# A change to a kernel

A Trainium2 kernel in raw Bass. Each change is traced through the code before it is run; then its result is given, and at the end why.

## The inputs

From the reference program:

~~~python
D_MODEL = 1024
BATCH = 1
SEQ = 256
DEPTH = 1
HEAD_DIM = 64
Q_BLOCK = 128
RMS_EPS = 1e-6
NEG_INF = -1e30
FORCE_SCORE = 1e9
N_BUCKETS = 32
BUCKET_EXACT = 16
BUCKET_MAX_DIST = 2048
A_HEADS = 4
A_CMP_LEN = 32
A_CMP_STRIDE = 16
A_PHI_HIDDEN = 128
A_SEL_BLOCK = 64
A_SEL_TOPK = 16
A_WINDOW = 512
B_GROUPS = ((128, 1), (512, 4), (2048, 16))
B_HEADS_PER_GROUP = 2
B_HEADS = B_HEADS_PER_GROUP * len(B_GROUPS)
C_HEADS = 4
D_HEADS = 4
D_Q_LORA = 256
D_KV_LORA = 128
D_NOPE = 64
D_ROPE = 32
D_VDIM = 64
ROPE_THETA = 10000.0
D_FF = 2816
FFN_CONV_WIDTH = 3
N_BRANCHES = 4
IN_SPLITS = (
    A_HEADS * HEAD_DIM,
    6 * HEAD_DIM,
    3 * A_HEADS,
    3 * B_HEADS * HEAD_DIM,
    3 * C_HEADS * HEAD_DIM,
    C_HEADS,
    D_Q_LORA,
    D_KV_LORA,
    D_ROPE,
)
D_IN = sum(IN_SPLITS)
A_OUT = A_HEADS * HEAD_DIM
B_OUT = B_HEADS_PER_GROUP * HEAD_DIM
C_OUT = C_HEADS * HEAD_DIM
D_OUT = D_HEADS * D_VDIM
DEPTH_2 = 2
CHUNK = 64
N_MEM = 256
EPS = 1e-6
IDX_HEADS = 8
def setup_inputs(seed=0):
    out = dict(first_inputs(seed))
    for name, value in second_inputs(seed + 1).items():
        if name != "x":
            out[name + "_2"] = value
    return out
def setup_inputs(seed=0):
    import zlib
    import numpy as np
    out = dict(_drawn_inputs(seed))
    spreads = {}
    factors = {'mla_q_norm': 3.219,
     'l0_ffn1_norm_2': 7.658,
     'l0_mix_norm_2': 3.895,
     'l0_a_q_norm_2': 8.0,
     'l0_a_k_norm_2': 8.0,
     'l0_idx_k_norm_2': 6.261,
     'l0_b_q_norm_2': 8.0,
     'l0_b_k_norm_2': 8.0,
     'l0_b_lq1_2': 8.0,
     'l0_b_lk1_2': 8.0,
     'l0_b_lq2_2': 21.416,
     'l0_b_subln_2': 8.0,
     'l0_mem_norm_2': 8.0,
     'l0_mem_src_norm_2': 8.0,
     'l0_mem_q_norm_2': 8.0,
     'l0_mem_k_norm_2': 8.0,
     'l0_ffn2_norm_2': 8.0,
     'l1_ffn1_norm_2': 8.0,
     'l1_mix_norm_2': 8.0,
     'l1_c_q_norm_2': 8.0,
     'l1_c_k_norm_2': 8.0,
     'l1_c_rel_bias_2': 4.272,
     'l1_mem_norm_2': 8.0,
     'l1_mem_src_norm_2': 8.0,
     'l1_mem_q_norm_2': 8.0,
     'l1_mem_k_norm_2': 8.0,
     'l1_ffn2_norm_2': 32.293,
     'l0_b_lk2_2': 8.0}
    for name, (base, spread) in spreads.items():
        noise = np.random.default_rng([zlib.crc32(name.encode()), seed]).standard_normal(out[name].shape)
        drawn = base * np.exp(spread * noise) if base else spread * noise
        out[name] = jnp.asarray(drawn.astype(out[name].dtype))
    for name, factor in factors.items():
        out[name] = (out[name] * factor).astype(out[name].dtype)
    return out
~~~

## The kernel

This version passes the check below. Parts that the changes do not touch are left out, as marked.

~~~python
import math
import numpy as np
import concourse.bass as bass
from concourse import mybir
F32 = mybir.dt.float32
F32R = mybir.dt.float32r
ACT = mybir.ActivationFunctionType
ALU = mybir.AluOpType
AX = mybir.AxisListType
P = 128
S = 256
NB = S // P
D = 1024
KT = D // P
DH = 64
FF = 2816
FT = FF // P
EPS = 1e-6
NEG = -1e30
TAKEN = -3e38
HALF = 512
# ... lines 22 to 38 left out
    def __init__(self, **widths):
        self.at, self.n = {}, 0
        for name, w in widths.items():
            self.at[name] = (self.n, w)
            self.n += w
# ... lines 44 to 61 left out
    end = np.arange(15) * 16 + 31
# ... lines 63 to 85 left out
    def __init__(self, first, count, width):
        self.first, self.count, self.width = first, count, width
        self.per = SLOT // width
        self.slots = -(-count // self.per)
# ... lines 90 to 104 left out
    a_q, kv, b, c = 0, 256, 652, 1804
    tiles = []
# ... lines 107 to 109 left out
    for base in (b, b + 384):
        for t in range(3):
            tiles += h64(base, 2 * t) + h64(base, 2 * t + 1)
    for base in (c, c + 256):
        for t in range(2):
            tiles += h64(base, 2 * t) + h64(base, 2 * t + 1)
    rows = (h64(kv, 3) + h64(kv, 5) + list(range(640, 652)) + list(range(b + 768, b + 1152))
            + list(range(c + 512, c + 768)) + list(range(2572, 2576)) + list(range(2576, 2992)))
# ... lines 118 to 135 left out
    out, first = {}, 0
# ... lines 137 to 141 left out
    plan, slots = stream_plan()
# ... lines 143 to 147 left out
    tiles, rows = first_in_columns()
# ... lines 149 to 208 left out
    first = [x[n][0] for n in ("norm_attn_pre", "norm_ffn_pre", "norm_attn_post", "norm_ffn_post")]
# ... lines 210 to 215 left out
NAMES = ["squares_ready", "sums_ready", "means_ready", "roots_ready", "rows_scaled", "tiles_turned",
         "turned_by_act", "turned_by_dve", "highs_ready", "banks_filled", "drained_by_act", "drained_by_dve",
         "gates_ready", "hidden_ready", "convolved", "scores_ready", "logits_ready", "probs_ready",
         "probs_turned", "probs_copied", "out_ready", "out_taken", "inputs_ready", "partial_ready",
         "act_step", "dve_step", "sum_step", "rows_turned", "high_turned", "low_turned", "norm_squares",
         "norm_means", "norm_roots", "inverse_ready", "wide_ready", "wide_turned", "row_ready", "scaled_ready"]
class Steps:
    def __init__(self, engine, sem):
        self.engine, self.sem, self.n = engine, sem, 0
# ... lines 225 to 228 left out
class Core:
    def __init__(self, nc, stream):
        self.nc = nc
        self.plan, self.slots = stream_plan()
# ... lines 233 to 252 left out
        turned = self.top
        self.t = t("t", [P, 23, S])
        self.oh = self.over("oh", [P, KT, S], F32R, turned)
        self.ol = self.over("ol", [P, KT, S], F32R, turned + KT * S * 4)
        xn = self.xn_at = self.top
        self.xn = t("xn", [P, NB, D])
# ... lines 259 to 266 left out
        self.bias = t("bias", [P, 16, S])
        self.gain = t("gain", [P, 2, D])
# ... lines 269 to 273 left out
        self.stat = t("stat", [P, 80])
# ... lines 275 to 278 left out
        self.ident = CONST(self.const, "ident")
        self.products = self.u[:, 1, 2600:3368].rearrange("p (b g h d) -> p b g h d", b=NB, g=3, h=2)
        self.bank = [nc.alloc_psum_tensor(f"bank{i}", [P, HALF], F32) for i in range(8)]
        sem = nc.alloc_semaphore
        self.slot_loaded = [sem(f"slot_loaded{i}") for i in range(RING)]
        self.high_split, self.low_split, self.slot_used = sem("high_split"), sem("low_split"), sem("slot_used")
# ... lines 285 to 288 left out
        self.loads = 0
# ... lines 290 to 297 left out
    def split_high(self, act, last):
        for n in range(self.act_next, min(last + LEAD, self.slots - 1) + 1):
            act.wait_ge(self.slot_loaded[n % RING], 16 * (n // RING + 1))
            act.activation(self.high[:, n % RING, :], self.raw[:, n % RING, :], ACT.Copy).then_inc(self.high_split, 1)
            self.act_next = n + 1
    def split_low(self, dve, last):
        for n in range(self.dve_next, min(last + LEAD, self.slots - 1) + 1):
            dve.wait_ge(self.high_split, n + 1)
            if n in self.unsplit:
                dve.drain().then_inc(self.low_split, 1)
                self.dve_next = n + 1
                continue
            dve.tensor_tensor(self.low[:, n % RING, :], self.raw[:, n % RING, :],
                              self.high[:, n % RING, :].bitcast(F32), ALU.subtract).then_inc(self.low_split, 1)
            self.dve_next = n + 1
# ... lines 313 to 315 left out
        at, r = m.offset(i), m.slot(i) % RING
        cut = slice(at, at + (width or m.width))
# ... lines 318 to 336 left out
    def __init__(self, core):
        self.core = core
    def tensor(self, pe, s):
        pass
    def scalar(self, act, s):
        pass
    def vector(self, dve, s):
        pass
# ... lines 345 to 347 left out
    def __init__(self, core, dram):
        super().__init__(core)
        self.dram = dram
        self.table = core.u[:, 0, 0:TABLE.n]
# ... lines 352 to 355 left out
    def tensor(self, pe, s):
        c = self.core
        pe.wait_ge(c.first_loaded, 16 * len(self.loads()))
        mm(pe, c.bank[0][0:10, 0:TOE], PARAM(c.param, "rel")[0:32], TABLE(self.table, "hot_rel")[0:32],
           True, True).then_inc(s["out_ready"], 1)
        mm(pe, c.bank[1][0:12, 0:TOE], PARAM(c.param, "t5")[0:32], TABLE(self.table, "hot_t5")[0:32],
           True, True).then_inc(s["out_ready"], 1)
    def scalar(self, act, s):
        self.core.split_high(act, 0)
    def vector(self, dve, s):
        c = self.core
        c.split_low(dve, 0)
        dve.wait_ge(s["out_ready"], 2)
        dve.tensor_tensor(c.small_rows[0:10, 0, :], c.bank[0][0:10, 0:TOE], TABLE(self.table, "rel_mask")[0:10],
                          ALU.add).then_inc(s["out_taken"], 1)
        dve.tensor_copy(c.small_rows[0:12, 1, :], c.bank[1][0:12, 0:TOE]).then_inc(s["out_taken"], 1)
class Loads:
    def __init__(self, *pairs):
        self.pairs = pairs
    def start(self, core, pool):
        for dst, src in self.pairs:
# ... lines 377 to 385 left out
class Turn(Stage):
    def __init__(self, core, batches, base=0):
        super().__init__(core)
        self.base, self.batches = base, []
# ... lines 390 to 411 left out
        for g, need, sources, width, kind, dst, gain in self.batches[n][1]:
# ... lines 413 to 425 left out
        for i, src, factor, at in segments:
# ... lines 427 to 435 left out
        for g, need, sources, width, kind, dst, gain in self.batches[n][1]:
# ... lines 437 to 446 left out
    def scale_rows(self, dve, s, n, step):
        c = self.core
        segments, _, cols = self.batches[n]
        for i, src, factor, at in segments:
# ... lines 451 to 456 left out
        for i, src, factor, at in segments:
            w, f2 = src.shape[2], factor * factor
            m = dve.tensor_scalar(c.stat[:, at], c.stat[:, at], 1.0 / (w * f2), EPS / f2, ALU.mult, ALU.add)
            if i == segments[-1][0]:
                m.then_inc(s["means_ready"], 1)
        if segments:
            dve.wait_ge(s["roots_ready"], self.roots[n])
            step(dve.reciprocal(c.stat[:, cols], c.stat[:, cols]))
        for i, src, factor, at in segments:
# ... lines 466 to 470 left out
            m.then_inc(s["rows_scaled"], 1)
    def copy_low(self, dve, s, n):
        for g, need, sources, width, kind, dst, gain in self.batches[n][1]:
            if "dve" not in self.by[g]:
                continue
            ps = self.bank(g)[0:width, 0:len(sources) * P].rearrange("p (n q) -> p n q", q=P)
# ... lines 477 to 489 left out
    def tensor(self, pe, s):
        for n in range(len(self.batches)):
            self.turn_rows(pe, s, n)
    def scalar(self, act, s):
        for n in range(len(self.batches)):
            self.square_rows(act, s, n)
            self.copy_high(act, s, n)
    def vector(self, dve, s):
        step = Steps(dve, s["dve_step"])
        for n in range(len(self.batches)):
# ... lines 500 to 514 stand in the diff
                last = pe.transpose(self.bank(k)[:, b * P:(b + 1) * P], self.rows[:, b, k * P:(k + 1) * P],
                                    self.core.ident)
            last.then_inc(s["rows_turned"], 1)
    def arrive(self, pe, s, k):
        pe.wait_ge(s["low_turned"], k + 1)
    def row(self, pe, s):
        if not self.norm:
            return
        c = self.core
        pe.wait_ge(s["low_turned"], self.tiles)
        pe.wait_ge(s["wide_ready"], 1)
# ... lines 526 to 534 stand in the diff
        if not self.norm:
            return
        for b in range(NB):
            act.activation(c.xn[:, b, :], self.rows[:, b, :], ACT.Square, accum_out=c.inv[:, b:b + 1])\
# ... lines 539 to 547 stand in the diff
                i = dve.tensor_tensor(low, self.bank(k), high, ALU.subtract)
            else:
                i = dve.scalar_tensor_tensor(low, self.bank(k), self.gain[:, k:k + 1], high, ALU.mult, ALU.subtract)
            i.then_inc(s["low_turned"], 1)
# ... lines 552 to 554 left out
        dve.tensor_scalar(c.inv[:, 0:2], c.inv[:, 0:2], 1.0 / D, EPS, ALU.mult, ALU.add).then_inc(s["norm_means"], 1)
        dve.wait_ge(s["norm_roots"], 1)
        dve.reciprocal(c.inv[:, 2:4], c.inv[:, 0:2]).then_inc(s["inverse_ready"], 1)
        dve.wait_ge(s["inverse_ready"], 1)
        dve.tensor_scalar(c.inv[:, 4:6], c.inv[:, 2:4], factor, None, ALU.mult).then_inc(s["scaled_ready"], 1)
# ... lines 560 to 567 left out
class ProjectTurned(Stage):
    def __init__(self, core, name, tiles, source, dram, loads):
        super().__init__(core)
        self.dram = dram
        self.m, self.tiles, self.source, self.loads = core.plan[name], tiles, source, loads
        self.last = [(t + 1) * KT - 1 for t in range(tiles)]
        self.others = [sum(not self.m.ends_slot(i) for i in self.last[:t + 1]) for t in range(tiles)]
    def gpsimd(self, pool, s):
        c = self.core
        for rows, n, heads in (("rel_rows", 0, 10), ("t5_rows", 1, 12)):
# ... lines 578 to 596 left out
    def scalar(self, act, s):
        self.source.scalar(act, s)
        self.core.split_high(act, self.m.slot(self.last[-1]))
    def vector(self, dve, s):
        c = self.core
        self.source.vector(dve, s, row=True)
        for t in range(self.tiles):
            c.split_low(dve, self.m.slot(self.last[t]))
            if t == 0:
                self.source.take_row(dve, s)
            c.wait_output(dve, self.m, self.last[t], s, self.others[t])
# ... lines 608 to 621 stand in the diff
    def rows_there(self, engine, s, n):
        engine.wait_ge(s["drained_by_act"], n + 1)
        engine.wait_ge(s["drained_by_dve"], n + 1)
    def tensor(self, pe, s):
# ... lines 626 to 629 left out
        for n, (m, i0, kts, width, dst) in enumerate(self.jobs):
            if n >= 2:
                self.rows_there(pe, s, n - 2)
            for j, k in enumerate(kts):
# ... lines 634 to 636 left out
                for b in range(NB):
                    cut = slice(b * P, (b + 1) * P)
# ... lines 639 to 650 left out
    def scalar(self, act, s):
# ... lines 652 to 655 left out
        for n, (m, i0, kts, width, dst) in enumerate(self.jobs):
            c.split_high(act, m.slot(i0 + len(kts) - 1))
            c.wait_output(act, m, i0 + len(kts) - 1, s, self.others[n])
            act.activation(dst[0], c.bank[2 * (n % 2)][:, 0:width], ACT.Copy,
                           scale=c.inv[:, 2:3] if self.scale else 1.0).then_inc(s["drained_by_act"], 1)
# ... lines 661 to 668 left out
        step = Steps(dve, s["dve_step"])
        if self.source:
            self.source.vector(dve, s)
        for n, (m, i0, kts, width, dst) in enumerate(self.jobs):
# ... lines 673 to 686 left out
class Residual(Stage):
    def __init__(self, core, name, x, kts, factor=1.0, gain=None, loads=None, source=None):
        super().__init__(core)
        self.source = source
        self.m, self.x, self.kts, self.factor, self.gain, self.loads = core.plan[name], x, kts, factor, gain, loads
# ... lines 692 to 695 left out
    def tensor(self, pe, s):
# ... lines 697 to 700 left out
        for k in range(self.kts):
            self.input_wait(pe, s, k)
            for half in range(2):
                i = 2 * k + half
                w = c.piece(pe, m, i)
                for b in range(NB):
                    cut = slice(b * P, (b + 1) * P)
# ... lines 708 to 710 left out
    def row_factor(self, b):
        return self.factor
# ... lines 713 to 715 left out
    def scalar(self, act, s):
        c = self.core
        if self.source:
            self.source.scalar(act, s)
# ... lines 720 to 725 stand in the diff
                act.activation(c.square[:, b, half * HALF:(half + 1) * HALF], c.bank[4 + 2 * b + half][:, :], ACT.Square,
                               accum_out=c.stat[:, 2 * b + half:2 * b + half + 1]).then_inc(s["squares_ready"], 1)
        act.wait_ge(s["means_ready"], 1)
        act.activation(c.stat[:, 4:6], c.stat[:, 4:6], ACT.Sqrt).then_inc(s["roots_ready"], 1)
    def vector(self, dve, s):
        c = self.core
        if self.source:
            self.source.vector(dve, s)
# ... lines 734 to 757 stand in the diff
        self.up, self.conv, self.rows = core.plan[up], conv, source
        work = core.square[:, :, :].rearrange("p a b -> p (a b)")
        part = lambda at, n, w: work[:, at:at + n * w].rearrange("p (n w) -> p n w", n=n)
        self.product = part(0, 2, S)
        self.silu = part(2 * S, 3, S)
        self.mixed = part(2 * S, 3, HALF)
        self.scaled_in = part(2 * S + 3 * HALF, 2, HALF)
    def row_factor(self, b):
        return self.core.inv[:, 4 + b:5 + b]
    def tensor(self, pe, s):
        c = self.core
        self.rows.tensor(pe, s)
        for f in range(FT):
            if f == 1:
                self.rows.row(pe, s)
            if f >= 4:
                pe.wait_ge(s["partial_ready" if self.conv else "gates_ready"], f - 3)
# ... lines 775 to 785 left out
    def scalar(self, act, s):
# ... lines 787 to 789 left out
        bias = PARAM(c.param, "conv_b")
        late = 1 if self.conv else 0
        c.split_high(act, self.up.first)
        for step in range(FT + 1 + late):
            if step < FT:
                c.split_high(act, self.up.first + step + 1)
            if step < FT and self.conv:
                f = step
                act.wait_ge(s["partial_ready"], f + 1)
                if f >= 3:
                    act.wait_ge(s["gates_ready"], f - 2)
# ... lines 801 to 815 left out
    def vector(self, dve, s):
        c = self.core
        self.rows.vector(dve, s, self.factor, row=True)
        w = PARAM(c.param, "conv_w").rearrange("p (j f) -> p j f", j=3)
        taps, late = 0, 1 if self.conv else 0
        row = c.inv_row[:, :]
        c.split_low(dve, self.up.first)
        for step in range(FT + 2 + late):
            if step < FT:
# ... lines 825 to 837 left out
                else:
                    if f >= 3:
                        dve.wait_ge(s["gates_ready"], f - 2)
                    dve.tensor_tensor(self.silu[:, f % 3, :], ps[:, 0:S], row, ALU.mult).then_inc(s["convolved"], 1)
# ... lines 842 to 856 left out
            if 0 <= step - late - 1 < FT:
                f = step - late - 1
                dve.wait_ge(s["inputs_ready"], f + 1)
# ... lines 860 to 863 left out
                dve.tensor_tensor(self.product[:, f % 2, :], gate, value, ALU.mult).then_inc(s["gates_ready"], 1)
# ... lines 865 to 869 left out
            if step < FT:
                c.split_low(dve, self.up.first + step + 1)
# ... lines 872 to 883 stand in the diff
                    i = half * KT + k
                    w = c.piece(pe, gate, i)
                    for b in range(NB):
                        cut = slice(b * P, (b + 1) * P)
                        last = mm3(pe, c.bank[2 * half + b][:, :], (c.xh[:, k, cut], c.xl[:, k, cut]), w,
                                   k == 0, k == KT - 1)
# ... lines 890 to 895 stand in the diff
                    w = c.piece(pe, branch, i)
                    for b in range(NB):
                        cut = slice(b * P, (b + 1) * P)
                        last = mm3(pe, c.bank[4 + 2 * half + b][:, :], (c.oh[:, k, cut], c.ol[:, k, cut]), w,
                                   j == 0, j == len(kts) - 1)
                    c.release(last, branch, i)
    def scalar(self, act, s):
        c = self.core
# ... lines 904 to 910 stand in the diff
                for b in range(NB):
                    q = 2 * half + b
                    if n:
                        act.wait_ge(s["out_taken"], 4 * (n - 1) + q + 1)
                    act.activation(c.square[:, q // 2, (q % 2) * HALF:(q % 2 + 1) * HALF], c.bank[q][:, :],
                                   ACT.Sigmoid, scale=c.inv[:, 2 + b:3 + b]).then_inc(s["gates_ready"], 1)
    def vector(self, dve, s):
        c = self.core
        step = Steps(dve, s["dve_step"])
# ... lines 920 to 926 stand in the diff
                for b in range(NB):
                    q = 2 * half + b
                    dve.wait_ge(s["gates_ready"], 4 * n + q + 1)
                    g = c.square[:, q // 2, (q % 2) * HALF:(q % 2 + 1) * HALF]
                    out = c.xn[:, b, half * HALF:(half + 1) * HALF]
                    if n == 0:
                        dve.tensor_tensor(out, g, c.bank[4 + q][:, :], ALU.mult).then_inc(s["out_taken"], 1)
                    else:
                        dve.wait_ge(s["out_taken"], 4 * n + q)
                        step(dve.tensor_tensor(c.square[:, 2, 0:HALF], g, c.bank[4 + q][:, :], ALU.mult))
                        dve.tensor_tensor(out, out, c.square[:, 2, 0:HALF], ALU.add).then_inc(s["out_taken"], 1)
class Unit:
    def __init__(self, q, k, v, parts, scale, dv, finish, cols, bias=None, minus=False, extra=None):
        self.q, self.k, self.v, self.parts, self.scale, self.dv = q, k, v, parts, scale, dv
        self.finish, self.cols, self.bias, self.minus, self.extra = finish, cols, bias, minus, extra
        self.n, self.nk = len(q), sum(parts)
class Attention(Stage):
    def __init__(self, core, units, select=None, loads=None):
        super().__init__(core)
        self.units, self.select, self.loads = units, select, loads
# ... lines 947 to 953 left out
        bank = self.core.bank[self.SCORE_BANKS[i % 3]]
        return bank[:, :].rearrange("p (n k) -> p n k", n=2)[:, 0:u.n, 0:u.nk]
    def tensor(self, pe, s):
        c, units = self.core, self.units
        def score(i):
            u = units[i]
            if i >= 3:
                pe.wait_ge(s["logits_ready" if units[i - 3].bias is not None else "probs_ready"], i - 2)
            ps = self.scores(i)
# ... lines 963 to 1022 left out
    def vector(self, dve, s):
        c, units = self.core, self.units
        step = Steps(dve, s["dve_step"])
# ... lines 1026 to 1041 left out
        def finish(i):
# ... lines 1043 to 1046 left out
            ps = c.bank[4 + i % 2][:, 0:u.n * u.dv].rearrange("p (n d) -> p n d", n=u.n)
            u.finish(dve, step, u, ps).then_inc(s["out_taken"], 1)
# ... lines 1049 to 1057 left out
def scaled(core, dst, factor=None, add=False):
    def finish(dve, step, u, ps):
# ... lines 1060 to 1065 left out
        for j in range(u.n):
            col = u.cols.start + j * (u.cols.step or 1)
            last = dve.scalar_tensor_tensor(dst[:, j, :], ps[:, j, :], core.rden[:, col:col + 1], dst[:, j, :],
# ... lines 1069 to 1073 left out
class Compress(Stage):
    def __init__(self, core):
# ... lines 1076 to 1084 left out
        self.t1 = free[:, 576:584].rearrange("p (b h) -> p b h", b=NB)
        self.t2 = free[:, 592:600].rearrange("p (b h) -> p b h", b=NB)
        self.cq = free[:, 608:616].rearrange("p (b h) -> p b h", b=NB)
# ... lines 1088 to 1101 stand in the diff
        mm(pe, c.bank[2][:, 4:8], ones, self.lf[:, 0, :], True, False)
        mm(pe, c.bank[2][:, 4:8], upto, self.lf[:, 1, :], False, True).then_inc(s["scores_ready"], 1)
        for h in range(4):
            ps = c.bank[3 + h // 2][:, (h % 2) * S:(h % 2 + 1) * S]
            mm(pe, ps[:, 0:P], self.spread[:, 0, h, :], upto, True, True)
# ... lines 1107 to 1118 stand in the diff
        step(act.activation(self.t2, self.t2, ACT.Exp, scale=-1.0))
        act.activation(self.t2, self.t2, ACT.Ln, bias=1.0).then_inc(s["means_ready"], 1)
# ... lines 1121 to 1126 stand in the diff
    def vector(self, dve, s):
        c = self.core
        step = Steps(dve, s["dve_step"])
        step(dve.memset(c.xn[:, 1, :], 0.0))
        for rows, at in ((slice(0, DH), 0), (slice(DH, P), 16)):
            tok = c.t[rows, 4, :].rearrange("p (c l) -> p l c", l=16)
            pos = PARAM(c.param, "cmp_pos")[rows]
            for part in range(2):
                cut = slice(16 * part, 16 * part + 16)
                last = dve.tensor_tensor(self.x[rows, cut, at:at + 15], tok[:, :, part:part + 15],
                                         pos[:, cut].unsqueeze(2).to_broadcast([DH, 16, 15]), ALU.add)
        last.then_inc(s["inputs_ready"], 1)
        bias = PARAM(c.param, "f_bias")
# ... lines 1140 to 1146 stand in the diff
           .then_inc(s["partial_ready"], 1)
        dve.wait_ge(s["roots_ready"], 1)
        gates = self.gates.rearrange("p b (h r) -> p b h r", r=3)
        for b in range(NB):
            dve.tensor_scalar(self.cmp_gates[:, b, :], gates[:, b, :, 0], CONST(c.const, "cmp_valid")[:, b:b + 1],
                              None, ALU.mult)
        dve.wait_ge(s["scores_ready"], 2)
        step(dve.tensor_copy(self.cq, c.bank[2][:, 0:8].rearrange("p (b h) -> p b h", b=NB)))
# ... lines 1155 to 1170 stand in the diff
        step = Steps(dve, s["dve_step"])
        for b in range(NB):
# ... lines 1173 to 1176 left out
            kv = self.kv(b).rearrange("p (h d) -> p h d", h=4)
            rope = self.rope(b).unsqueeze(1)
            for n, x in ((4, q[:, :, DH:96]), (1, rope)):
# ... lines 1180 to 1182 left out
                dve.tensor_tensor(t[:, 0], x1, w(cos), ALU.mult)
                dve.tensor_tensor(t[:, 1], x2, w(sin), ALU.mult)
                dve.tensor_tensor(t[:, 2], x2, w(cos), ALU.mult)
                step(dve.tensor_tensor(t[:, 3], x1, w(sin), ALU.mult))
# ... lines 1187 to 1193 stand in the diff
        c = core
        cut = slice(base, base + 12)
        shape = lambda a: a.rearrange("p (b g h) -> p b g h", b=NB, g=3)
        self.nm, self.den = shape(c.nmax[:, cut]), shape(c.den[:, cut])
        self.e = shape(c.rden[:, cut])
        self.m = c.stat[:, 0:4].rearrange("p (b h) -> p b h", b=NB)
        self.sum = c.stat[:, 4:8].rearrange("p (b h) -> p b h", b=NB)
        self.products = kept_products
        self.t = c.square[:, 0, 0:768].rearrange("p (b g h d) -> p b g h d", b=NB, g=3, h=2)
    def scalar(self, act, s):
        act.wait_ge(s["inputs_ready"], 1)
        for b in range(NB):
            last = act.activation(self.e[:, b], self.e[:, b], ACT.Exp)
        last.then_inc(s["probs_ready"], 1)
    def vector(self, dve, s):
        step = Steps(dve, s["dve_step"])
# ... lines 1210 to 1212 left out
        for g in range(3):
            last = dve.tensor_tensor(e[:, :, g], m, nm[:, :, g], ALU.subtract)
        last.then_inc(s["inputs_ready"], 1)
# ... lines 1216 to 1222 left out
        for g in range(3):
            last = dve.tensor_tensor(e[:, :, g], e[:, :, g], total, ALU.mult)
        step(last)
        for b in range(NB):
            x = self.products[:, b].rearrange("p g h d -> p (g h) d")
            w = e[:, b].rearrange("p g h -> p (g h)").unsqueeze(2).to_broadcast([P, 6, DH])
            last = dve.tensor_tensor(self.t[:, b].rearrange("p g h d -> p (g h) d"), x, w, ALU.mult)
# ... lines 1230 to 1235 left out
    def __init__(self, core, q, k, weights):
        super().__init__(core)
        self.q, self.k, self.weights = q, k, weights
        c = core
        self.relu = c.square[:, 0, :].rearrange("p (n j k) -> p n j k", n=2, j=2)
        self.score = c.xn[:, 1, 0:HALF].rearrange("p (b k) -> p b k", b=NB)
        self.best = c.xn[:, 1, HALF:HALF + 16].rearrange("p (b k) -> p b k", b=NB)
        self.w = c.square[:, 2, 0:16].rearrange("p (b h) -> p b h", b=NB)
        self.units = [(b, pair) for b in range(NB) for pair in ((0, 2), (1, 3), (4, 6), (5, 7))]
    def tensor(self, pe, s):
        c = self.core
        for i, (b, pair) in enumerate(self.units):
            nk = (b + 1) * P
            if i >= 2:
                pe.wait_ge(s["probs_ready"], i - 1)
            for j, h in enumerate(pair):
                last = mm(pe, c.bank[i % 2][:, j * S:j * S + nk], self.q(h)[:, b * P:(b + 1) * P],
                          self.k(h)[:, 0:nk], True, True)
            last.then_inc(s["scores_ready"], 1)
    def scalar(self, act, s):
        c = self.core
        for i, (b, pair) in enumerate(self.units):
            nk = (b + 1) * P
            act.wait_ge(s["scores_ready"], i + 1)
            if i >= 2:
                act.wait_ge(s["out_taken"], i - 1)
            ps = c.bank[i % 2][:, :].rearrange("p (j k) -> p j k", j=2)[:, :, 0:nk]
            act.activation(self.relu[:, i % 2, :, 0:nk], ps, ACT.Relu, scale=DH ** -0.5)\
               .then_inc(s["probs_ready"], 1)
    def vector(self, dve, s):
        c = self.core
        step = Steps(dve, s["dve_step"])
# ... lines 1268 to 1295 left out
class Lambda(Stage):
    def vector(self, dve, s):
        c = self.core
        step = Steps(dve, s["dve_step"])
        lam = PARAM(c.param, "lam").rearrange("p (n d) -> p n d", n=4)
        for n in range(2):
            step(dve.tensor_tensor(c.square[:, 0, n * DH:(n + 1) * DH], lam[:, 2 * n, :], lam[:, 2 * n + 1, :], ALU.mult))
        dve.tensor_reduce(c.small[:, 144:146], c.square[:, 0, 0:2 * DH].rearrange("p (n d) -> p n d", n=2),
                          AX.X, ALU.add).then_inc(s["sums_ready"], 1)
        dve.wait_ge(s["probs_ready"], 1)
# ... lines 1306 to 1319 stand in the diff
        super().__init__(core)
        self.out = out
# ... lines 1322 to 1325 left out
def half(tile, h, cols=slice(None)):
    return tile[(h % 2) * DH:(h % 2 + 1) * DH, h // 2, cols]
def block_cut(b):
    return slice(b * P, (b + 1) * P)
def first_units(c, compress):
# ... lines 1331 to 1352 left out
    base = 2 * len(units)
    for b in range(NB):
        nk, parts = (b + 1) * P, [P] * (b + 1)
        keys, qs = slice(0, nk), block_cut(b)
        for heads in ((0, 2), (1, 3), (4,), (5,)):
# ... lines 1358 to 1360 left out
            cut = slice(heads[0], heads[-1] + 1, 2)
# ... lines 1362 to 1365 left out
    at = base + 12
# ... lines 1367 to 1386 left out
def head_batch(c, at, width, t0, gain, head=DH):
    segments, groups = [], []
    for b in range(NB):
        rows = c.u[:, b, at:at + width]
# ... lines 1391 to 1397 left out
def memory_stages(c, layer):
# ... lines 1399 to 1404 left out
    out = [Project(c, x, [(wq, 0, range(KT), HALF, [u[:, b, D:D + HALF] for b in range(NB)])],
                   source=Source(c, c.h, x, gain=f"l{layer}_mem", norm=True), scale=True),
           Project(c, x, [(wkv, n * KT, range(KT), HALF, [u[:, b, n * HALF:(n + 1) * HALF] for b in range(NB)])
                          for n in range(2)], source=Source(c, mem, x, gain=f"l{layer}_src", norm=True), scale=True,
                   batches=[both, None])]
# ... lines 1410 to 1418 left out
    turned = (c.oh, c.ol)
    out.append(Residual(c, f"wo{layer}", turned, heads, source=Source(c, c.o, turned, heads, base=0)))
    return out
def out_turn(c, tiles, gain=None, segments=()):
    groups = []
    for b in range(NB):
        for q in range(0, tiles, 4):
            n = min(4, tiles - q)
            cut = (slice(None), slice(q, q + n), block_cut(b))
            groups.append((len(segments), [c.o[:, b, (q + j) * P:(q + j + 1) * P] for j in range(n)], P, "pair",
                           (c.oh[cut], c.ol[cut]), gain if q >= 4 else None))
    return Turn(c, [(list(segments), groups)])
# ... lines 1431 to 1433 left out
def first_mixer(c, dram):
    x, u = (c.xh, c.xl), c.u
    segments, groups = [], []
    for b in range(NB):
        q, kv = u[:, b, 784:1040], u[:, b, 1040:1168]
        segments += [(q.unsqueeze(1), 1.0), (kv.unsqueeze(1), 1.0)]
        for tile, rows, g in ((0, q[:, 0:P], "mla_q"), (1, q[:, P:2 * P], "mla_q"), (2, kv, "mla_kv")):
            col = PARAM(c.param, g)[:, tile % 2:tile % 2 + 1]
            cut = (slice(None), slice(tile, tile + 1), block_cut(b))
            groups.append((2 * b + (2 if tile == 2 else 1), [rows], P, "pair", (c.latent_h[cut], c.latent_l[cut]), col))
    m = c.plan["in_n"]
    jobs = [(m, i * KT, range(KT), w, [u[:, b, n * HALF:n * HALF + w] for b in range(NB)])
            for i, (n, w) in enumerate(((1, HALF), (2, 1200 - 2 * HALF), (0, HALF)))]
    st = [ProjectTurned(c, "in_t", 15, Source(c, c.h, x, gain="attn_pre", norm=True), dram,
                        Loads(spread(dram["rel_rows"], dram["rel_wide"]))),
          Project(c, x, jobs,
                  Loads((c.bias[:, 0:10, :], toeplitz(dram["rel_wide"], 10)),
# ... lines 1451 to 1472 stand in the diff
    x, u, t = (c.xh, c.xl), c.u, c.t
    m, tail = c.plan["even"], c.plan["even_tail"]
    jobs = [(tail, 0, range(KT), 136, [u[:, b, 3584:3720] for b in range(NB)])]
    jobs += [(m, n * KT, range(KT), HALF, [u[:, b, n * HALF:(n + 1) * HALF] for b in range(NB)]) for n in range(7)]
# ... lines 1477 to 1483 stand in the diff
    units = []
    for b in range(NB):
        nk, parts = (b + 1) * P, [P] * (b + 1)
        keys, qs = slice(0, nk), block_cut(b)
# ... lines 1488 to 1508 left out
    st.append(out_turn(c, 8, PARAM(c.param, "subln"), norms))
    return st
def odd_mixer(c, dram):
    x, u, t, m = (c.xh, c.xl), c.u, c.t, c.plan["odd"]
# ... lines 1513 to 1519 stand in the diff
        keys, qs = slice(0, nk), block_cut(b)
        for q in range(4):
# ... lines 1522 to 1530 left out
def stages_of(c, dram, out):
    x, turned = (c.xh, c.xl), (c.oh, c.ol)
    mem = dram["mem"].rearrange("(b p) d -> p b d", p=P)
    rows = lambda gain: Source(c, c.h, x, gain=gain, norm=True)
    st = [Setup(c, dram)]
    st += first_mixer(c, dram)
    st += [Ffn(c, "up", "down", rows("ffn_pre"), gain=c.gain[:, 1, :], conv=True,
               loads=Loads((c.bias[:, 0:12, :], toeplitz(dram["t5_wide"], 12))))]
    for layer in range(2):
# ... lines 1540 to 1544 left out
        else:
            st += odd_mixer(c, dram)
            st.append(Residual(c, "odd_out", turned, KT, loads=Loads((c.u[:, :, 2048:3072], mem)),
                               source=Source(c, c.o, turned, base=0)))
        st += memory_stages(c, layer)
        after = [(c.bias[:, 0:16, :], toeplitz(dram["band_wide"], 16))] if layer == 0 else []
# ... lines 1551 to 1555 left out
    core = Core(nc, dram["stream"])
# ... lines 1557 to 1596 left out
def kernel(**inputs):
# ... lines 1598 to 1606 left out
    dram = {k: nc.dram_tensor(k + "_dram", v.shape, F32, kind="ExternalInput").ap() for k, v in arrays.items()}
    for name, heads in (("rel_rows", 10), ("t5_rows", 12)):
        dram[name] = nc.dram_tensor(name + "_dram", (heads, TOE), F32, kind="Internal").ap()
    for name, heads in (("rel_wide", 10), ("t5_wide", 12), ("band_wide", 16)):
        dram[name] = nc.dram_tensor(name + "_dram", (heads, P, TOE), F32, kind="Internal").ap()
# ... lines 1612 to 1615 left out
~~~

## The check

Each version is built for the chip and then run in the instruction-level simulator with its race detector on. The run must end, and the outputs must be finite and agree with the reference within bounds. A version can fail by a data race, a semaphore race, a deadlock, NaN or inf, wrong values, a read of memory that it has not written, or a refusal by the build. The simulator fills memory that was never written with NaN and refuses most reads of bytes that still belong to an earlier tile.

## Change 1, to the kernel above

~~~diff
--- before.py
+++ after.py
@@ -500,15 +500,15 @@
             self.scale_rows(dve, s, n, step)
             self.copy_low(dve, s, n)
 class Source:
-    def __init__(self, core, rows, dst, tiles=KT, gain=None, norm=False, base=4):
+    def __init__(self, core, rows, dst, tiles=KT, gain=None, norm=False, base=2):
         self.core, self.rows, self.dst, self.tiles, self.norm = core, rows, dst, tiles, norm
-        self.banks = (4, 5, 6, 7, 2, 3) if base == 4 else (0, 1, 2, 3)
+        self.banks = {0: (0, 1, 2, 3), 4: (4, 5, 6, 7), 2: (4, 5, 6, 7, 2, 3)}[base]
         n = ROWS.index(gain) * KT if gain else None
         self.gain = PARAM(core.param, "gains")[:, n:n + KT] if gain else None
     def bank(self, k):
         return self.core.bank[self.banks[k % len(self.banks)]][:, 0:S]
-    def tensor(self, pe, s):
-        for k in range(self.tiles):
+    def tensor(self, pe, s, first=0, end=KT):
+        for k in range(first, min(end, self.tiles)):
             if k >= len(self.banks):
                 pe.wait_ge(s["low_turned"], k - len(self.banks) + 1)
             for b in range(NB):
@@ -526,9 +526,9 @@
         for b in range(NB):
             last = pe.transpose(c.bank[7][:, b * P:(b + 1) * P], c.inv_wide[:, b, :], c.ident)
         last.then_inc(s["wide_turned"], 1)
-    def scalar(self, act, s):
-        c = self.core
-        for k in range(self.tiles):
+    def scalar(self, act, s, first=0, end=KT):
+        c = self.core
+        for k in range(first, min(end, self.tiles)):
             act.wait_ge(s["rows_turned"], k + 1)
             scale = 1.0 if self.gain is None else self.gain[:, k:k + 1]
             act.activation(self.dst[0][:, k, :], self.bank(k), ACT.Copy, scale=scale).then_inc(s["high_turned"], 1)
@@ -539,9 +539,9 @@
                .then_inc(s["norm_squares"], 1)
         act.wait_ge(s["norm_means"], 1)
         act.activation(c.inv[:, 0:2], c.inv[:, 0:2], ACT.Sqrt).then_inc(s["norm_roots"], 1)
-    def vector(self, dve, s, factor=1.0, row=False):
-        c = self.core
-        for k in range(self.tiles):
+    def vector(self, dve, s, factor=1.0, row=False, first=0, end=KT):
+        c = self.core
+        for k in range(first, min(end, self.tiles)):
             dve.wait_ge(s["high_turned"], k + 1)
             high, low = self.dst[0][:, k, :].bitcast(F32), self.dst[1][:, k, :]
             if self.gain is None:
@@ -608,14 +608,18 @@
             dve.tensor_tensor(c.t[:, t, :], c.bank[t % 4][:, 0:S], c.inv_row[:, :], ALU.mult)\
                .then_inc(s["drained_by_dve"], 1)
 class Project(Stage):
-    def __init__(self, core, x, jobs, loads=None, source=None, scale=False, batches=None):
+    def __init__(self, core, x, jobs, loads=None, source=None, scale=False, batches=None,
+                 masked=0):
         super().__init__(core)
+        self.masked = masked
         self.source, self.scale = source, scale
         self.x, self.jobs, self.loads = x, jobs, loads
         self.turn = Turn(core, batches or [None] * len(jobs), base=4)
         ends = [j[0].ends_slot(j[1] + len(j[2]) - 1) for j in jobs]
         self.others = [sum(not e for e in ends[:n + 1]) for n in range(len(jobs))]
     def gpsimd(self, pool, s):
+        if self.masked:
+            pool.memset(self.core.bias[0:DH, 0:self.masked, S - DH:S], NEG)
         if self.loads:
             self.loads.start(self.core, pool)
             self.loads.finish(self.core, pool)
@@ -720,6 +724,7 @@
         c.split_high(act, self.m.slot(self.m.count - 1))
         if self.gain is None:
             return
+        act.activation(c.stat[:, 8:9], c.ident[:, 0:1], ACT.Sqrt)
         act.wait_ge(c.slot_used, self.m.slot(self.m.count - 1) + 1)
         for b in range(NB):
             for half in range(2):
@@ -734,24 +739,24 @@
         c.split_low(dve, self.m.slot(self.m.count - 1))
         step = Steps(dve, s["sum_step"])
         dve.wait_ge(c.slot_used, self.m.slot(self.m.count - 1) + 1)
-        if self.gain is not None:
-            dve.wait_ge(s["squares_ready"], 4)
-            sums = c.stat[:, 0:4].rearrange("p (b f) -> p b f", f=2)
-            step(dve.tensor_reduce(c.stat[:, 4:6], sums, AX.X, ALU.add))
-            dve.tensor_scalar(c.stat[:, 4:6], c.stat[:, 4:6], 1.0 / D, EPS, ALU.mult, ALU.add)\
-               .then_inc(s["means_ready"], 1)
-            dve.wait_ge(s["roots_ready"], 1)
-            step(dve.reciprocal(c.stat[:, 4:6], c.stat[:, 4:6]))
-        for b in range(NB):
-            for half in range(2):
-                ps = c.bank[4 + 2 * b + half][:, :]
-                cut = slice(half * HALF, (half + 1) * HALF)
-                if self.gain is None:
-                    dve.scalar_tensor_tensor(c.h[:, b, cut], ps, self.row_factor(b), c.h[:, b, cut], ALU.mult, ALU.add)
-                else:
-                    step(dve.scalar_tensor_tensor(c.xn[:, b, cut], ps, c.stat[:, 4 + b:5 + b],
-                                                  self.gain[:, cut], ALU.mult, ALU.mult))
-                    dve.tensor_tensor(c.h[:, b, cut], c.h[:, b, cut], c.xn[:, b, cut], ALU.add)
+        quarters = [(b, slice(half * HALF, (half + 1) * HALF), c.bank[4 + 2 * b + half][:, :])
+                    for b in range(NB) for half in range(2)]
+        if self.gain is None:
+            for b, cut, ps in quarters:
+                dve.scalar_tensor_tensor(c.h[:, b, cut], ps, self.row_factor(b), c.h[:, b, cut], ALU.mult, ALU.add)
+            return
+        for n, (b, cut, ps) in enumerate(quarters):
+            dve.wait_ge(s["squares_ready"], n + 1)
+            dve.tensor_tensor(c.xn[:, b, cut], ps, self.gain[:, cut], ALU.mult).then_inc(s["out_ready"], 1)
+        sums = c.stat[:, 0:4].rearrange("p (b f) -> p b f", f=2)
+        step(dve.tensor_reduce(c.stat[:, 4:6], sums, AX.X, ALU.add))
+        dve.tensor_scalar(c.stat[:, 4:6], c.stat[:, 4:6], 1.0 / D, EPS, ALU.mult, ALU.add).then_inc(s["means_ready"], 1)
+        dve.wait_ge(s["roots_ready"], 1)
+        step(dve.reciprocal(c.stat[:, 4:6], c.stat[:, 4:6]))
+        dve.wait_ge(s["out_ready"], 4)
+        for b, cut, ps in quarters:
+            dve.scalar_tensor_tensor(c.h[:, b, cut], c.xn[:, b, cut], c.stat[:, 4 + b:5 + b], c.h[:, b, cut],
+                                     ALU.mult, ALU.add)
 class Ffn(Residual):
     def __init__(self, core, up, down, source, factor=1.0, gain=None, conv=False, loads=None):
         super().__init__(core, down, (core.hh, core.hl), FT, factor, gain, loads)
@@ -872,12 +877,17 @@
         Residual.vector(self, dve, s)
 class Merge(Stage):
     TILES = ((0, 1), (2,), (3, 4), (5, 6))
+    def __init__(self, core):
+        super().__init__(core)
+        self.source = Source(core, core.o, (core.oh, core.ol), 7, base=4)
     def tensor(self, pe, s):
         c = self.core
         for n in range(4):
             branch, gate = c.plan[f"branch{n}"], c.plan[f"gate{n}"]
             kts = self.TILES[n]
             for half in range(2):
+                if n == 0:
+                    self.source.tensor(pe, s, 4 * half, 4 * half + 4)
                 if n:
                     pe.wait_ge(s["gates_ready"], 4 * (n - 1) + 2 * half + 2)
                 for k in range(KT):
@@ -890,6 +900,8 @@
                     c.release(last, gate, i)
             if n:
                 pe.wait_ge(s["out_taken"], 4 * n)
+            else:
+                pe.wait_ge(s["low_turned"], self.source.tiles)
             for half in range(2):
                 for j, k in enumerate(kts):
                     i = half * len(kts) + j
@@ -904,7 +916,11 @@
         for n in range(4):
             gate = c.plan[f"gate{n}"]
             for half in range(2):
+                if n == 0 and half == 0:
+                    self.source.scalar(act, s, 0, 4)
                 c.split_high(act, gate.first + 2 * half + 1)
+                if n == 0 and half == 0:
+                    self.source.scalar(act, s, 4)
                 if half:
                     c.split_high(act, gate.first + gate.slots)
                 act.wait_ge(c.slot_used, gate.first + 2 * half + 2)
@@ -920,7 +936,11 @@
         for n in range(4):
             gate = c.plan[f"gate{n}"]
             for half in range(2):
+                if n == 0 and half == 0:
+                    self.source.vector(dve, s, first=0, end=4)
                 c.split_low(dve, gate.first + 2 * half + 1)
+                if n == 0 and half == 0:
+                    self.source.vector(dve, s, first=4)
                 if half == 0:
                     c.split_low(dve, gate.first + gate.slots)
                     dve.wait_ge(c.slot_used, gate.first + gate.slots + 1)
@@ -1088,14 +1108,17 @@
         self.spread = c.square[:, 0, :].rearrange("p (b h q) -> p b h q", b=NB, h=4)
         self.gates = core.small[:, 96:96 + 24].rearrange("p (b g) -> p b g", b=NB)
         self.cmp_gates = core.small[:, 128:136].rearrange("p (b h) -> p b h", b=NB)
-    def tensor(self, pe, s):
-        c = self.core
-        pe.wait_ge(s["inputs_ready"], 1)
-        for l in range(32):
+    def blocks(self, pe, first, end):
+        c = self.core
+        for l in range(first, end):
             c.piece(pe, self.m, l)
             w = c.raw[:, self.m.slot(l) % RING, self.m.offset(l):self.m.offset(l) + P]
             last = mm(pe, c.bank[0][:, 0:32], w, self.x[:, l, :], l == 0, l == 31)
             c.release(last, self.m, l)
+    def tensor(self, pe, s):
+        c = self.core
+        pe.wait_ge(s["inputs_ready"], 1)
+        self.blocks(pe, 0, 16)
         pe.wait_ge(s["partial_ready"], 1)
         upto, ones = CONST(c.const, "upto"), CONST(c.const, "ones")
         mm(pe, c.bank[2][:, 0:4], upto, self.lf[:, 0, :], True, True)
@@ -1107,12 +1130,12 @@
             mm(pe, ps[:, P:S], self.spread[:, 0, h, :], ones, True, False)
             last = mm(pe, ps[:, P:S], self.spread[:, 1, h, :], upto, False, True)
         last.then_inc(s["scores_ready"], 1)
+        self.blocks(pe, 16, 32)
         pe.wait_ge(s["gates_ready"], 1)
         mm(pe, c.bank[5][:, 0:16], PARAM(c.param, "w2k"), self.g[:, 0, :], True, True)
         mm(pe, c.bank[6][0:16, 0:DH], self.g[:, 1, :], PARAM(c.param, "w2v"), True, True).then_inc(s["out_ready"], 1)
     def scalar(self, act, s):
         c = self.core
-        c.split_high(act, self.m.first + self.m.slots - 1)
         step = Steps(act, s["act_step"])
         act.wait_ge(s["sums_ready"], 1)
         step(act.activation(self.t2, self.t1, ACT.Abs))
@@ -1121,6 +1144,7 @@
         for b in range(NB):
             last = act.activation(self.gates[:, b, :], c.u[:, b, 128:140], ACT.Sigmoid)
         last.then_inc(s["roots_ready"], 1)
+        c.split_high(act, self.m.first + self.m.slots - 1)
         act.wait_ge(c.slot_used, self.m.first + self.m.slots)
         act.activation(self.g, c.bank[0][:, 0:32].rearrange("p (a c) -> p a c", a=2), ACT.Gelu_apprx_tanh)\
            .then_inc(s["gates_ready"], 1)
@@ -1140,7 +1164,6 @@
         for b in range(NB):
             last = dve.tensor_tensor(self.t1[:, b, :], c.u[:, b, 780:784], bias, ALU.add)
         last.then_inc(s["sums_ready"], 1)
-        c.split_low(dve, self.m.first + self.m.slots - 1)
         dve.wait_ge(s["means_ready"], 1)
         step(dve.scalar_tensor_tensor(self.lf, self.t1, 0.0, self.t2, ALU.min, ALU.subtract))
         dve.tensor_copy(self.spread, self.lf.unsqueeze(3).to_broadcast([P, NB, 4, P]))\
@@ -1155,16 +1178,19 @@
         causal = CONST(c.const, "causal")
         for b in range(NB):
             nk = (b + 1) * P
+            if b == 1:
+                dve.wait_ge(s["gates_ready"], 1)
             for h in range(4):
                 ps = c.bank[3 + h // 2][:, (h % 2) * S:(h % 2) * S + nk]
                 dve.scalar_tensor_tensor(c.forget[:, b, h, 0:nk], ps, self.cq[:, b, h:h + 1], causal[:, S - nk:S],
                                          ALU.subtract, ALU.subtract)
+        c.split_low(dve, self.m.first + self.m.slots - 1)
         dve.wait_ge(s["out_ready"], 1)
         dve.tensor_copy(self.k[:, 0:15], c.bank[5][:, 0:15])
         dve.tensor_copy(self.v[0:15, :], c.bank[6][0:15, 0:DH])
-class Rope(Stage):
-    def __init__(self, core, q, kv, rope, k):
-        super().__init__(core)
+class Rope(Turn):
+    def __init__(self, core, groups, q, kv, rope, k):
+        super().__init__(core, [((), groups)])
         self.q, self.kv, self.rope, self.k = q, kv, rope, k
     def vector(self, dve, s):
         c = self.core
@@ -1187,7 +1213,8 @@
                 dve.tensor_tensor(x1, t[:, 0], t[:, 1], ALU.subtract)
                 step(dve.tensor_tensor(x2, t[:, 2], t[:, 3], ALU.add))
             dve.tensor_copy(k[:, :, 0:DH], kv[:, :, 0:DH])
-            dve.tensor_copy(k[:, :, DH:96], rope.to_broadcast([P, 4, 32]))
+            dve.tensor_copy(k[:, :, DH:96], rope.to_broadcast([P, 4, 32])).then_inc(s["rows_scaled"], 1)
+        self.copy_low(dve, s, 0)
 class Dilated(Stage):
     def __init__(self, core, kept_products, base):
         super().__init__(core)
@@ -1306,14 +1333,10 @@
         step(dve.tensor_tensor(c.small[:, 140:141], c.small[:, 147:148], c.small[:, 146:147], ALU.subtract))
         step(dve.tensor_scalar(c.small[:, 140:141], c.small[:, 140:141], -LAMBDA_INIT, None, ALU.add))
         dve.tensor_copy(c.small[:, 141:142], c.small[:, 140:141])
-        dve.memset(c.bias[0:DH, 0:12, S - DH:S], NEG)
     def scalar(self, act, s):
         c = self.core
         act.wait_ge(s["sums_ready"], 1)
         act.activation(c.small[:, 146:148], c.small[:, 144:146], ACT.Exp).then_inc(s["probs_ready"], 1)
-class MaskBand(Stage):
-    def vector(self, dve, s):
-        dve.memset(self.core.bias[0:DH, 0:16, S - DH:S], NEG)
 LAMBDA_INIT = 0.8 - 0.6 * math.exp(0.0)
 class Store(Stage):
     def __init__(self, core, out):
@@ -1451,22 +1474,21 @@
                         (c.gain[:, 0, :], dram_row(dram, "attn_post")), (c.gain[:, 1, :], dram_row(dram, "ffn_post"))),
                   scale=True, batches=[None, (segments, groups), None])]
     m = c.plan["mla"]
+    turned = []
+    for b in range(NB):
+        for n, at in enumerate((1200, 2096)):
+            turned.append((b + 1, [u[:, b, at + 96 * h:at + 96 * (h + 1)] for h in range(4)], 96, "f32",
+                           c.t[0:96, 15 + 4 * n:19 + 4 * n, block_cut(b)], None))
     st += [Project(c, (c.latent_h, c.latent_l),
                    [(m, 0, (0, 1), 384, [u[:, b, 1200:1584] for b in range(NB)]),
                     (m, 2, (2,), HALF, [u[:, b, 1584:2096] for b in range(NB)])]),
-           Rope(c, lambda b: u[:, b, 1200:1584], lambda b: u[:, b, 1584:2096], lambda b: u[:, b, 1168:1200],
+           Rope(c, turned, lambda b: u[:, b, 1200:1584], lambda b: u[:, b, 1584:2096], lambda b: u[:, b, 1168:1200],
                 lambda b: u[:, b, 2096:2480])]
-    groups = []
-    for b in range(NB):
-        for n, at in enumerate((1200, 2096)):
-            groups.append((0, [u[:, b, at + 96 * h:at + 96 * (h + 1)] for h in range(4)], 96, "f32",
-                           c.t[0:96, 15 + 4 * n:19 + 4 * n, block_cut(b)], None))
     compress = Compress(c)
     units, base = first_units(c, compress)
-    st += [Turn(c, [([], groups)]), compress,
+    st += [compress,
            Attention(c, units, loads=Loads(*[spread(dram[n + "_rows"], dram[n + "_wide"]) for n in ("t5", "band")])),
-           Dilated(c, c.products, base),
-           out_turn(c, 7), Merge(c),
+           Dilated(c, c.products, base), Merge(c),
            Residual(c, "w_o", x, KT, gain=c.gain[:, 0, :], source=Source(c, c.xn, x, base=0))]
     return st
 def even_mixer(c, dram):
@@ -1477,7 +1499,8 @@
     batches = [head_batch(c, 3584, P, 12, "idx_k"), head_batch(c, 0, HALF, 0, "a_q"), head_batch(c, HALF, HALF, 4, "a_k"),
                head_batch(c, 2 * HALF, HALF, 8, None), head_batch(c, 3 * HALF, HALF, 13, "b_q"),
                head_batch(c, 4 * HALF, HALF, 17, "b_k"), None, None]
-    st = [Project(c, x, jobs, source=Source(c, c.h, x, gain="l0_mix", norm=True), scale=True, batches=batches)]
+    st = [Project(c, x, jobs, source=Source(c, c.h, x, gain="l0_mix", norm=True), scale=True, batches=batches,
+                  masked=12)]
     select = (Select(c, lambda h: half(t[:, 8:12, :], h), lambda h: t[(h % 2) * DH:(h % 2 + 1) * DH, 12, :],
                      lambda b: u[:, b, 3712:3720]))
     st += [Lambda(c), select]
@@ -1513,7 +1536,7 @@
     batches = [head_batch(c, n * HALF, HALF, 4 * n, "c_q" if n < 2 else "c_k") for n in range(4)] + [None, None]
     st = [Project(c, x, [(m, n * KT, range(KT), HALF, [u[:, b, n * HALF:(n + 1) * HALF] for b in range(NB)])
                          for n in range(6)], source=Source(c, c.h, x, gain="l1_mix", norm=True), scale=True,
-                  batches=batches), MaskBand(c)]
+                  batches=batches, masked=16)]
     units = []
     for b in range(NB):
         nk, parts = (b + 1) * P, [P] * (b + 1)
~~~

### Trace

1. Hunks in order.
- Source: default `base=2` with a bank map; `tensor`, `scalar` and `vector` take `first`/`end`.
- Project: `masked` makes Pool memset `bias[0:64, 0:masked, 192:256]`.
- Residual: a dummy Sqrt into `stat[:, 8:9]`; DVE now writes `ps*gain` to `xn` per quarter (`out_ready`) and scales later.
- Merge: owns a Source of 7 tiles (banks 4..7, `c.o` to `c.oh`/`c.ol`), interleaved with the first gate.
- Compress: 32 blocks split 16/16; `split_high` and `split_low` move later; a `gates_ready` wait comes before `forget` b=1.
- Rope: becomes a Turn and increments `rows_scaled`.
- Lambda and MaskBand lose their memsets.
- first_mixer, even_mixer and odd_mixer are rewired to match.

2. Source map. Do old callers change banks? The old default gave (4,5,6,7,2,3), and the new default 2 gives the same tuple. `base=0` gives 0..3 as before. `first=0, end=KT` gives `range(0, min(8, tiles))`, the old range since tiles is at most 8. No caller seen gets different work.

3. Pool memset. Who else touches `bias` in those Projects? The t5 load is in the earlier Ffn stage, and the even and odd Project constructors pass no loads, so nothing writes bias beside it there. Readers are the attention stages. The memset carries no increment; the removed DVE memsets carried none either, so both rest on the stage boundary, whose lines are left out. Pool writing SBUF in float32 over these 64 partitions is legal; PSUM is the memory it cannot access.

4. Residual, PSUM. ACT squares banks 4, 5, 6, 7, incrementing `squares_ready` each time. DVE waits `n + 1`, then reads bank 4+n. At n=0, DVE reads bank 4 while ACT may read bank 5; at n=3, ACT has finished bank 7. The Trainium skill's page on PSUM raises a collision only within one bank and quadrant, so the pair stays apart. PE has finished, by the `slot_used` wait.

5. Residual, SBUF. Could the earlier `xn` write hit a reader? For `w_o` the source rows are `xn`; `source.vector` on DVE waits `high_turned`, which follows `rows_turned`, and the weights' last `slot_used` is later still. In Ffn, any hidden operand laid over `xn` is finished at that same `slot_used`. `square` is a separate scratch, as Merge uses both at once.

6. Residual, arithmetic. The reduce follows `squares_ready` 4 (the n=3 wait). `step` waits each time; mean, Sqrt and reciprocal are chained by `means_ready` and `roots_ready`. `dve.wait_ge(s["out_ready"], 4)` covers the four `xn` writes. The result `(ps*gain)*r + h` equals the old one up to rounding. `stat[:, 8:9]` is disjoint from 0:6; Sqrt of identity entries is 0 or 1. Whether Ffn's hidden lines also use `out_ready` cannot be read; the printed Ffn lines use other names.

7. Merge, first trips. PE transposes k=0..3 into banks 4..7 with no wait, then gate half 0 into banks 0 and 1. ACT copies those four, then splits through `gate.first + 1 + LEAD`. DVE takes `low_turned` to 4, then does its splits. PE half 0 needs gate slots first and first+1 (four 512-wide pieces a slot, the 2048 that `gate.first + 2 * half + 1` implies), and both splits are issued before either engine waits for tile 4. No circle here.

8. Merge, second part. Before half 1, k=4, 5, 6 wait `low_turned` 1, 2, 3, already reached, and reuse banks 4, 5, 6. ACT then meets `rows_turned` 5..7 and DVE `high_turned` 5..7. Does the branch then overwrite a bank still being read? `pe.wait_ge(s["low_turned"], self.source.tiles)` waits for 7, and each low follows its high copy. This also orders `oh`/`ol` before the branch matmuls. ACT's Sigmoid on `square` comes after `rows_turned` 7, so all reads of `c.o` are over by then. With `norm` false the Source scalar ends at `if not self.norm`; the matching vector lines are left out, but other norm-less Sources run through the same body.

9. Rope. b=0: rotations, copies, then the last `tensor_copy` increments `rows_scaled` to 1; b=1 gives 2. Groups carry `b + 1` in the `need` field, so PE should wait 1 for the b=0 groups and 2 for b=1; the waiting line in `turn_rows` is left out. Another user of `need`, `2 * b + 1 or 2`, counts scaled segments in the same way. The widths are 4 heads of 96 in `u` at 1200 and 2096, as in the removed Turn. ACT and DVE write `c.t[0:96, 15:23]` while DVE rotates `u[:, 1]`. Rope's scratch address is left out.

10. Compress, accumulation. Bank 0 stays open from l=0 to l=31 with matmuls to banks 2, 3 and 4 in between. `first_mm` clears only its own bank on that page, so bank 0's bits survive.

11. Compress, x. The memset of `c.xn[:, 1, :]` shows where `self.x` probably lives (32 by 32 floats). PE now reads it during blocks 16..31, while DVE writes `forget`. Could `forget` overlay it? It has NB × 4 × S floats, the size of `xn`, so its b=1 half would lie on x. `dve.wait_ge(s["gates_ready"], 1)` before b=1 follows ACT's wait for the last `slot_used`, so all x reads are over. The b=0 half would fall on `xn[:, 0]`.

12. Compress, slots. Can PE get its weights? 128-wide pieces at 2048 make 16 a slot, so two slots. DVE's `split_low` now follows `gates_ready`, which follows PE's block 31. If `c.piece` waits `low_split`, both slots must have been split already. The `mla` Project's splits run to its last slot + `LEAD`. With `LEAD` of 2 or more, both following slots (if these come next in the stream) are ready before Compress begins. With `LEAD` of 1 the second slot is not, and DVE, PE and ACT would form a circle. `LEAD` and `piece` are in left-out lines; the circle is unproved.

13. With `LEAD` 2, ACT's later `split_high` asks for first+3; for a ring of 3 that load needs slot first released, which block 15 does, needing only `inputs_ready`. ACT's `means_ready` is before the split, so `partial_ready` and `scores_ready` proceed. DVE's closing `split_low` then meets `high_split`, and `out_ready` comes after Gelu. No circle in that case.

14. Weighing. The riskiest new access is the `forget` write beside PE's reads of x, closed by the `gates_ready` wait. The main remaining doubt is a deadlock in Compress if `LEAD` is below 2; after it, Rope's hidden scratch. No printed line establishes a fault, so the forecast is a pass.

Verdict before the run: it passes the check (chance of passing: 72 in 100).

### Result

The version passed the check.

## Why change 1 passed

A near version failed with a data race:

~~~text
RaceCondition: Single-core race (core 0)
WRITE(forget_66) without proper synchronization with prior op READ(xn_63) which is PE instruction #596, but this WRITE is only synchronized with PE instructions through #595.
Prior Instruction I-756 :  PE Matmult wait:S[low_split]>=17 out=[dt.float32@bank0_set:[[512, 128], [1, 32]]] in=[dt.float32@xn_63_set+1536:[[2048, 128], [1, 32]], dt.float32@raw_49_set:[[8192, 128], [1, 128]]] start_tensor_calc=False stop_tensor_calc=False tile_size=(128, 128) tile_position=(0, 0) 
[cut]
~~~

From that version to this one:

~~~diff
--- before.py
+++ after.py
@@ -1179,4 +1179,6 @@
         for b in range(NB):
             nk = (b + 1) * P
+            if b == 1:
+                dve.wait_ge(s["gates_ready"], 1)
             for h in range(4):
                 ps = c.bank[3 + h // 2][:, (h % 2) * S:(h % 2) * S + nk]
~~~

The riskiest place is Compress, where `self.blocks(pe, 16, 32)` now follows the matmul that raises `scores_ready`. Before the change, all 32 blocks stood ahead of that matmul, so DVE's `dve.wait_ge(s["scores_ready"], 2)` also covered every read of `self.x`. Afterwards, of those reads, it covers only blocks 0 to 15.

The near version's message names the pair. Its PE read starts at `xn_63_set+1536` in rows of 2048 elements: 1536 = 1024 + 16 × 32, so it is block 16, in `xn[:, 1]`. The conflicting write is to `forget_66`, ordered only with PE instructions through #595, while the read is #596. That fits #595 being the last spread matmul, which raises `scores_ready`.

The differing lines are `if b == 1:` and `dve.wait_ge(s["gates_ready"], 1)`. ACT raises `gates_ready` with the Gelu, after `act.wait_ge(c.slot_used, self.m.first + self.m.slots)`, hence after the last block has read x. The TensorE page has matmuls complete in program order, so the final release covers blocks 16 to 31. The b = 0 half needs no such wait, as the pass with only b = 1 guarded shows in the simulator.

The deciding rule, from the message and the code: a semaphore orders only the PE work issued up to its increment.

On a chip. No chip run of this version is shown, and a pass in the simulator leaves that open.

The trace in hindsight. Step 11 decided it: it placed `forget`'s b = 1 half on x and closed it with the `gates_ready` wait. The overlay was a supposition there, since the allocation lines are left out; the near version's message confirms it.

Step 9 is false at "ACT and DVE write `c.t[0:96, 15:23]` while DVE rotates `u[:, 1]`": DVE's copies follow both rotations, because `self.copy_low(dve, s, 0)` stands after the b loop.

Steps 9, 12 and 13 rested on left-out lines. Step 13's "a ring of 3" was a guess; a raw row of 8192 elements with 2048 a slot gives 4. The pass settles step 12's circle and Rope's scratch for the simulator.

To carry over. When matmuls move past the one that signals a semaphore, list every buffer they still read and check that each later writer over those bytes, here an aliased `forget`, waits on something raised after the last moved read.
